# A change to a kernel

A Trainium2 kernel in raw Bass. Each change is traced through the code before it is run; then its result is given, and at the end why.

## The inputs

From the reference program:

~~~python
D_MODEL = 1024
BATCH = 1
SEQ = 512
DEPTH = 2
HEAD_DIM = 64
N_HEADS_A = D_MODEL // (2 * HEAD_DIM)
N_KV_GROUPS = 2
HEADS_PER_GROUP = N_HEADS_A // N_KV_GROUPS
A_WIDTH = N_HEADS_A * HEAD_DIM
KV_WIDTH = N_KV_GROUPS * HEAD_DIM
ROPE_DIM = HEAD_DIM // 4
ROPE_THETA = 500000.0
CMP_BLOCK = 32
CMP_STRIDE = 16
CMP_HIDDEN = 2 * HEAD_DIM
SEL_BLOCK = 64
SEL_TOPK = 16
WINDOW = 512
Q_CHUNK = 128
N_BRANCH = 3
CONV_WIDTH = 3
B_WIDTH = D_MODEL - A_WIDTH
P_IN = A_WIDTH + 6 * KV_WIDTH + N_BRANCH * N_HEADS_A + 3 * B_WIDTH
POOL_WINDOWS = (2, 4, 8, 16)
POOL_GROUP = D_MODEL // len(POOL_WINDOWS)
D_FF = 2816
N_EVEN = (DEPTH + 1) // 2
N_ODD = DEPTH // 2
EPS = 1e-6
NEG = -1e30
kernel_name = 'hybrid_nsa_shortconv_pool_macaron'
_drawn_inputs = setup_inputs
def setup_inputs(seed: int = 0) -> dict:
    key = jax.random.key(seed)
    ks = jax.random.split(key, 20)
    f32 = jnp.float32
    def nrm(k, shape, fan_in):
        return jax.random.normal(k, shape, f32) * (fan_in ** -0.5)
    def gain(k, shape):
        return 1.0 + 0.02 * jax.random.normal(k, shape, f32)
    x = jax.random.normal(ks[0], (BATCH, SEQ, D_MODEL), f32)
    positions = jnp.broadcast_to(jnp.arange(SEQ, dtype=jnp.int32), (BATCH, SEQ))
    return {
        'x': x,
        'positions': positions,
        'ffn_norm': gain(ks[1], (DEPTH, 2, D_MODEL)),
        'ffn_w_gate': nrm(ks[2], (DEPTH, 2, D_MODEL, D_FF), D_MODEL),
        'ffn_w_up': nrm(ks[3], (DEPTH, 2, D_MODEL, D_FF), D_MODEL),
        'ffn_w_down': nrm(ks[4], (DEPTH, 2, D_FF, D_MODEL), D_FF),
        'mix_norm': gain(ks[5], (DEPTH, D_MODEL)),
        'hyb_w_in': nrm(ks[6], (N_EVEN, D_MODEL, P_IN), D_MODEL),
        'hyb_q_norm': gain(ks[7], (N_EVEN, HEAD_DIM)),
        'hyb_k_norm': gain(ks[8], (N_EVEN, N_BRANCH, HEAD_DIM)),
        'hyb_cmp_pos': 0.02 * jax.random.normal(ks[9], (N_EVEN, 2, CMP_BLOCK, HEAD_DIM), f32),
        'hyb_cmp_w1': nrm(ks[10], (N_EVEN, 2, CMP_BLOCK * HEAD_DIM, CMP_HIDDEN), CMP_BLOCK * HEAD_DIM),
        'hyb_cmp_w2': nrm(ks[11], (N_EVEN, 2, CMP_HIDDEN, HEAD_DIM), CMP_HIDDEN),
        'hyb_conv_w': nrm(ks[12], (N_EVEN, CONV_WIDTH, B_WIDTH), CONV_WIDTH),
        'hyb_w_out': nrm(ks[13], (N_EVEN, A_WIDTH + B_WIDTH, D_MODEL), A_WIDTH + B_WIDTH),
        'pool_w': nrm(ks[14], (N_ODD, len(POOL_WINDOWS), POOL_GROUP, POOL_GROUP), POOL_GROUP),
        'pool_scale': 0.5 + 0.05 * jax.random.normal(ks[15], (N_ODD, D_MODEL), f32),
    }
def setup_inputs(seed=0):
    import zlib
    import numpy as np
    out = dict(_drawn_inputs(seed))
    spreads = {}
    factors = {'ffn_norm': 3.444,
     'hyb_q_norm': 8.0,
     'hyb_k_norm': 8.0,
     'hyb_cmp_pos': 8.0,
     'pool_scale': 8.0}
    for name, (base, spread) in spreads.items():
        noise = np.random.default_rng([zlib.crc32(name.encode()), seed]).standard_normal(out[name].shape)
        drawn = base * np.exp(spread * noise) if base else spread * noise
        out[name] = jnp.asarray(drawn.astype(out[name].dtype))
    for name, factor in factors.items():
        out[name] = (out[name] * factor).astype(out[name].dtype)
    return out
~~~

## The kernel

This version passes the check below. Parts that the changes do not touch are left out, as marked.

~~~python
from contextlib import ExitStack
import numpy as np
import concourse.bass as bass
from concourse import mybir
F32 = mybir.dt.float32
F32R = mybir.dt.float32r
BF16 = mybir.dt.bfloat16
I32 = mybir.dt.int32
ALU = mybir.AluOpType
ACT = mybir.ActivationFunctionType
AX_X = mybir.AxisListType.X
P = 128
T = 512
# ... lines 14 to 18 left out
DH = 64
HEADS = 8
NQ = 4
NC = 31
NCP = 32
# ... lines 24 to 39 left out
U_GROUP = (U_TAIL + 2, U_TAIL + 4, U_TAIL + 6, U_TAIL + 7)
# ... lines 41 to 68 left out
LAST_P = 24
OUT_AFTER = ((0, 1), (2, 3), (4, 5), (6, 7))
OUT_PARTS = ((0, 2), (2, 4), (4, 6), (6, 7), (7, 8))
R_FFN, R_MIX, R_PSC, R_CONV, R_QN, R_KN, R_POS, N_ROWS = 0, 32, 48, 56, 68, 69, 72, 104
# ... lines 73 to 76 left out
N_CONST = 770
# ... lines 78 to 101 left out
        for at, many in ((0, w), (N_BAND, counts)):
            c[:, N_CONST + at + BAND_AT[g]:N_CONST + at + BAND_AT[g] + P - 1 + w] = inside / many - (later == 0)
    return c
def circle_parts():
    out, rest = [], 2 * np.pi
    for bits in (9, 20):
        part = np.floor(rest * 2.0 ** bits) / 2.0 ** bits
# ... lines 109 to 113 left out
def at_least(eng, sem, value):
    if isinstance(value, int) and value <= 0:
        return
    eng.wait_ge(sem, value)
def build(nc, A, out):
    with ExitStack() as ctx:
        def sb(name, shape, dt=F32, where=ctx):
            return where.enter_context(nc.sbuf_tensor(name, shape, dt))
        def sem(name):
            return ctx.enter_context(nc.semaphore(name))
        consts = sb("consts", [P, N_CONST])
# ... lines 125 to 129 left out
        with ExitStack() as before_output:
            xg_hi = sb("xg_hi", [P, KD * T], F32R, before_output)
        out_rows = sb("out_rows", [P, NQ, D])
        xg_lo = sb("xg_lo", [P, KD * T], F32R)
# ... lines 134 to 149 left out
        eps_col = sb("eps_col", [P, 1])
        with ExitStack() as once:
            x_in = sb("x_in", [P, NQ, D], F32, once)
            rows = sb("rows", [N_ROWS, P], F32, once)
            pos_i = sb("pos_i", [1, T], I32, once)
            pos_f = sb("pos_f", [1, T], F32, once)
        with ExitStack() as ffn_ctx:
            act_hi = sb("act_hi", [P, KF * T], F32R, ffn_ctx)
            act_lo = sb("act_lo", [P, KF * T], F32R, ffn_ctx)
        with ExitStack() as mix_ctx:
            def mb(name, shape, dt=F32):
                return sb(name, shape, dt, mix_ctx)
            qf = mb("qf", [P, NQ * T])
            q_parts = mb("q_parts", [P, 2, T], F32R)
            k_hi = mb("k_hi", [P, 2, 2, T], F32R)
# ... lines 165 to 180 stand in the diff
            hid_hi = mb("hid_hi", [P, 2, DH], F32R)
            hid_lo = mb("hid_lo", [P, 2, DH], F32R)
            kcv = mb("kcv", [P, 2, DH])
            kcm = mb("kcm", [P, 2, DH])
# ... lines 185 to 190 stand in the diff
            sq_tiles = sb("sq_tiles", [P, KD, T], F32, pool_ctx)
        ps_s = ctx.enter_context(nc.psum_tensor("ps_s", [P, 4, T], F32))
        ps_y = ctx.enter_context(nc.psum_tensor("ps_y", [P, 2, T], F32))
        ps_stat = ctx.enter_context(nc.psum_tensor("ps_stat", [P, T], F32))
        ps_aux = ctx.enter_context(nc.psum_tensor("ps_aux", [P, T], F32))
# ... lines 196 to 228 left out
        aux_free = sem("aux_free")
# ... lines 230 to 246 left out
        m1_ready = sem("m1_ready")
        rope_ready = sem("rope_ready")
# ... lines 249 to 255 stand in the diff
        w2_hi_ready = sem("w2_hi_ready")
        w2_lo_ready = sem("w2_lo_ready")
# ... lines 258 to 276 left out
        c_exp_done = sem("c_exp_done")
        c_sum_step = sem("c_sum_step")
# ... lines 279 to 288 stand in the diff
        band_landed = sem("band_landed")
        band_zeroed = sem("band_zeroed")
# ... lines 291 to 297 left out
        ident = consts[:, C_ID:C_ID + P]
        ones = consts[:, C_ONE:C_ONE + P]
        block_ones = consts[:, C_BLK:C_BLK + P]
        rot = consts[:, C_ROT:C_ROT + P]
        freq = consts[:, C_FREQ:C_FREQ + 1]
        def tile_of(tensor, d):
            return tensor[:, bass.ds(d * T, T)]
        turned_banks = [ps_y[:, 0, :], ps_y[:, 1, :], ps_stat[:, :], ps_s[:, 3, :], ps_s[:, 1, :], ps_aux[:, :],
                        ps_y[:, 0, :], ps_y[:, 1, :]]
        squared_tokens = [work[:, 0, :], work[:, 1, :], *(scratch[:, i, :] for i in range(4)), rstd[:, :], cos_t[:, 0:T]]
        def square_of(d):
# ... lines 309 to 318 stand in the diff
            return scratch[:, 2 * (s % 4) - 4:2 * (s % 4) - 2, :].rearrange("p b k -> p (b k)")
        def f32(ap):
            return ap.bitcast(F32)
        late_banks = [ps_stat[:, :], ps_y[:, 0, :], ps_y[:, 1, :], ps_aux[:, :]]
        z_banks = [[ps_s[:, b, :] for b in range(NQ)], late_banks]
        band_banks = [ps_s[:, 1, :], ps_s[:, 2, :], ps_s[:, 3, :], ps_aux[:, :], ps_stat[:, :], ps_y[:, 0, :], ps_y[:, 1, :],
                      ps_s[:, 1, :]]
        def band(g, b):
            width = min(T, b * P + P - 1 + WINDOWS[g]) - b * P
            if b:
                return consts[:, C_BAND + BAND_AT[g]:C_BAND + BAND_AT[g] + width]
# ... lines 330 to 334 left out
        def _(sp):
# ... lines 336 to 357 left out
            def load_vectors():
                sp.dma_start(consts[:, P:N_CONST], A["consts"][:, P:N_CONST]).then_inc(const_landed, 16)
# ... lines 360 to 382 left out
            def load_bands():
# ... lines 384 to 386 left out
                sp.dma_start(consts[:, C_BAND:C_BAND + N_BAND], A["consts"][:, N_CONST:early]).then_inc(band_landed, 16)
                sp.dma_start(cos_t[:, 0:BAND_AT[3]], A["consts"][:, early:early + BAND_AT[3]]).then_inc(band_landed, 16)
                sp.dma_start(sin_t[:, 0:N_BAND - BAND_AT[3]],
                             A["consts"][:, early + BAND_AT[3]:early + N_BAND]).then_inc(band_landed, 16)
# ... lines 391 to 426 left out
            for first, end in OUT_PARTS:
                sp.wait_ge(out_copied, end)
                sp.dma_start(out[0, :, first * P:end * P].rearrange("(q p) f -> p q f", p=P),
                             out_rows[:, :, first * P:end * P]).then_inc(out_stored, 16)
            sp.wait_ge(out_stored, 16 * len(OUT_PARTS))
        @block.tensor
        def _(pe):
            mm = nc.tensor.matmul
            def three(bank, hi, lo, x_hi, x_lo, first, last, **kw):
                mm(bank, hi, x_hi, start=first, stop=False, **kw)
                mm(bank, hi, x_lo, start=False, stop=False, **kw)
                return mm(bank, lo, x_hi, start=False, stop=last, **kw)
# ... lines 439 to 446 left out
            def first_unit():
                for place, k in enumerate(FIRST_ORDER):
# ... lines 449 to 461 left out
                    last_mm = mm(ps_s[:, 0, :], lo, tile_of(xg_hi, k), start=False, stop=place == KD - 1)
                last_mm.then_inc(unit_done, 1)
            def unit(n, i, bank, x_hi, x_lo, k0=0, first=True, last=True, version=None, midway=None):
                pe.wait_ge(lo_ready, n + 1 + 4 * i)
                order = range(BLOCKS[n]) if version is None else tile_order(version)
                for place, k in enumerate(order):
# ... lines 468 to 471 left out
                    last_mm = three(bank, w_hi[:, n % 2, k * P:(k + 1) * P], w_lo[:, n % 2, k * P:(k + 1) * P],
# ... lines 473 to 501 left out
            def first_pair(n):
                pe.wait_ge(lo_ready, n + 2)
                pe.wait_ge(x_ready, KD * 5 + 2)
                for k in range(KD):
                    pe.wait_ge(xg_lo_ready, KD * XG_OF[5] + k + 1)
                    for m in range(2):
                        last_mm = three(ps_s[:, 2 * m, :], w_hi[:, (n + m) % 2, k * P:(k + 1) * P], w_lo[:, (n + m) % 2, k * P:(k + 1) * P],
# ... lines 509 to 511 left out
            def spread_rstd():
                pe.wait_ge(const_landed, 16)
                pe.wait_ge(diag_ready, 1)
                for q in range(NQ):
                    last_mm = mm(ps_stat[:, q * P:(q + 1) * P], ones, work2[:, q * P:(q + 1) * P], start=True, stop=True)
# ... lines 517 to 549 left out
            def turn_x(q, tiles):
                pe.wait_ge(x_landed[NQ * (tiles[0] // 4) + q], 16)
                for d in tiles:
# ... lines 553 to 556 left out
                    turned = nc.tensor.transpose(turned_banks[d][:, q * P:(q + 1) * P], x_in[:, q, d * P:(d + 1) * P], ident)
                    if q == NQ - 1:
                        turned.then_inc(x_turned, 1)
# ... lines 560 to 567 left out
            def aux_start(name, i=0):
                pe.wait_ge(aux_free, AUX.index(name) + i)
            def head_stat(name, tile, i=0):
                pe.wait_ge(head_sq, head_tiles(name) + i)
                pe.wait_ge(ms_ready, STATS.index(name) + i)
                mm(ps_stat[:, :], block_ones, tile, start=True, stop=True).then_inc(stat_done, 1)
            def rotate(name, slot_, i=0):
                aux_start("rot_" + name, i)
                pe.wait_ge(gained, head_tiles(name) + i)
                mm(ps_aux[:, :], rot, work[:, slot_, :], start=True, stop=True).then_inc(aux_done, 1)
# ... lines 578 to 584 left out
            def compress(c):
# ... lines 586 to 588 left out
                for h in range(2):
                    n = U_W1 + 2 * c + h
                    pe.wait_ge(lo_ready, n + 1)
                    for k in range(KD):
                        at = (h * KD + k) * 2 * NCP
                        b_hi, b_lo = (pt_b[:, c, part + at:part + at + 2 * NCP].unsqueeze(1).to_broadcast([P, 4, 2 * NCP])
                                      for part in (0, 2 * T))
                        last_mm = three(ps_s[:, p % 4, 0:8 * NCP],
                                        w_hi[:, n % 2, k * P:(k + 1) * P], w_lo[:, n % 2, k * P:(k + 1) * P],
                                        b_hi, b_lo, h == 0 and k == 0, h == 1 and k == KD - 1)
                    last_mm.then_inc(unit_done, 1)
# ... lines 600 to 632 left out
            for c in range(2):
                pe.wait_ge(hid_lo_ready, c + 1)
                last_mm = three(ps_aux[:, c * 2 * NCP:(c + 1) * 2 * NCP], w2_hi[:, c, :], w2_lo[:, c, :],
                                hid_hi[:, c, :], hid_lo[:, c, :], True, True)
            last_mm.then_inc(aux_done, 1)
            def kc_stat():
                pe.wait_ge(head_sq, head_tiles("kc"))
                pe.wait_ge(ms_ready, STATS.index("kc"))
                mm(ps_stat[:, 0:2 * NCP], block_ones, kcm[:, 0, :], start=True, stop=True).then_inc(stat_done, 1)
            def kc_rotate():
                aux_start("rot_kc")
                pe.wait_ge(gained, head_tiles("kc"))
                mm(ps_aux[:, 0:2 * NCP], rot, kcv[:, 0, :], start=True, stop=True).then_inc(aux_done, 1)
            def vc_turn():
                aux_start("t_vc")
                for g in range(2):
                    t = nc.tensor.transpose(ps_aux[0:NCP, g * DH:(g + 1) * DH], kcv[0:DH, 1, g * NCP:(g + 1) * NCP],
                                            ident[0:DH, 0:DH])
                t.then_inc(aux_done, 1)
            def scores(j, s):
# ... lines 653 to 656 left out
                at_least(pe, exp_done, 8 * j + s - 1)
                query = q_parts[:, g, c * P:(c + 1) * P]
                wide = max(width, 2 * P)
                for br in range(2):
                    bank = ps_s[:, 2 * (s % 2) + br, :]
                    mm(bank[:, 0:wide], query, k_hi[:, br, g, 0:wide], start=True, stop=False)
                    mm(bank[:, c * P:width], ident_b[:, :], mask_b[:, 0:P], start=False, stop=False)
                    last_mm = mm(bank[:, 0:wide], query, k_lo[:, br, g, 0:wide], start=False, stop=True)
                last_mm.then_inc(qk_done, 1)
# ... lines 666 to 672 stand in the diff
                    mm(bank, query, kc_hi[:, g, :], start=True, stop=False)
                    mm(bank, ident_b[:, :], mask_b[:, P + c * NCP:P + (c + 1) * NCP], start=False, stop=False)
                    last_mm = mm(bank, query, kc_lo[:, g, :], start=False, stop=True)
                last_mm.then_inc(c_qk_done, 1)
            def turn_c(j, g):
                pe.wait_ge(c_p_scaled, 2 * j + g + 1)
                for c in range(NQ):
                    t = nc.tensor.transpose(ps_stat[0:NCP, c * P:(c + 1) * P], prob_c[:, c, :], ident)
                t.then_inc(c_pt_done, 1)
# ... lines 682 to 688 stand in the diff
                        t = nc.tensor.transpose(ps_y[:, br, k * P:(k + 1) * P], prob_of(s)[:, at:at + P], ident)
# ... lines 690 to 708 stand in the diff
                    if not (last and s + 2 >= 8):
                        scores(j, s + 2)
                    if first and s == 3:
                        pe.wait_ge(probs_zeroed, 1)
                    if s % 2 and not (first and s == 1):
# ... lines 714 to 717 left out
                    if s in (3, 7) and not (last and s == 7):
# ... lines 719 to 730 left out
            pe.wait_ge(aux_free, len(AUX))
# ... lines 732 to 742 left out
            def from_attention(d):
                n = U_OUT + d
                for k in range(4):
                    last_mm = three(ps_s[:, 2 + d % 2, :], w_hi[:, n % 2, k * P:(k + 1) * P],
                                    w_lo[:, n % 2, k * P:(k + 1) * P],
                                    tile_of(xg_hi, k), tile_of(xg_lo, k), False, k == 3)
                last_mm.then_inc(unit_done, 1)
# ... lines 750 to 752 left out
            pe.wait_ge(o_lo_ready, 16)
# ... lines 754 to 765 left out
            def mix(g, b, k):
                n, bank = U_GROUP[g], z_banks[g // 2][b][:, g % 2 * 2 * P:(g % 2 + 1) * 2 * P]
# ... lines 768 to 772 left out
            def mix_group(g):
                pe.wait_ge(lo_ready, U_GROUP[g] + 1)
                pe.wait_ge(xg_lo_ready, KD * XG_OF[4] + 2 * g + 2)
                for b in range(NQ):
                    for k in range(2):
                        last_mm = mix(g, b, k)
                last_mm.then_inc(unit_done, 1)
            def token_sums():
                pe.wait_ge(ss_step, KD * 5)
                pe.wait_ge(sq_ready, KD * 4)
                for b in range(NQ):
                    mm(ps_aux[:, b:b + 1], ss[:, b * P:(b + 1) * P], one_col, start=True, stop=False)
                    last_mm = mm(ps_aux[:, b:b + 1], square_of(KD - 1)[:, b * P:(b + 1) * P], one_col, start=False, stop=True)
                last_mm.then_inc(stat_done, 1)
            def band_product(d):
                g, bank = d // 2, band_banks[d]
# ... lines 789 to 797 left out
                for b in range(NQ):
                    cols_ = band(g, b)
                    last_mm = mm(bank[:, b * P:b * P + cols_.shape[1]], z_t[:, b, d * P:(d + 1) * P], cols_, start=False,
                                 stop=b == NQ - 1)
                last_mm.then_inc(band_done, 1)
# ... lines 803 to 834 left out
        def _(act):
            def copy(dst, src):
                return nc.scalar.copy(dst, src)
# ... lines 838 to 851 left out
            def sums_high(version):
                act.wait_ge(ss_step, KD * (version + 1))
                copy(ss_parts[:, 0, :], ss[:, :]).then_inc(ss_hi_ready, 1)
# ... lines 855 to 860 left out
            def up(ffn, b, i, first=False):
                for u in range(4):
# ... lines 863 to 871 left out
                    else:
                        act.wait_ge(a_ready, KF * ffn + f + 1)
                        copy(tile_of(act_hi, f), work[:, u // 2, :]).then_inc(act_hi_ready, 1)
# ... lines 875 to 882 left out
            def square_tokens(h, q):
                act.wait_ge(x_landed[NQ * h + q], 16)
                at = NQ * h + q
                nc.scalar.activation(squared_tokens[at], x_in[:, q, h * T:(h + 1) * T], ACT.Square,
                                     accum_out=sums_t[:, at:at + 1]).then_inc(token_sq, 1)
# ... lines 888 to 921 left out
            def rope_tables():
                act.wait_ge(const_landed, 16)
                copy(ones_r[:, :], ones)
                copy(ident_b[:, :], ident).then_inc(consts_cast, 1)
                copy(mask_b[:, :], consts[:, C_MASK:C_CMASK + NQ * NCP]).then_inc(consts_cast, 1)
# ... lines 927 to 932 left out
            act.dma_start(consts[:, 0:P], A["consts"][:, 0:P]).then_inc(ident_landed, 16)
# ... lines 934 to 936 left out
            act.wait_ge(aux_free, 1)
# ... lines 938 to 951 left out
            def split_keys(br):
                act.wait_ge(rope_ready, head_tiles("ks") + br)
                for g in range(2):
                    for h in range(2):
                        last = copy(k_hi[h * DH:(h + 1) * DH, br, g, :], work[g * DH:(g + 1) * DH, br, :])
                last.then_inc(k_hi_ready, 1)
            def odd_keys(c):
                act.wait_ge(pair_step, c + 1)
# ... lines 960 to 968 stand in the diff
            def tanh(c):
                act.wait_ge(gelu_in, c + 1)
                nc.scalar.activation(hid[:, 1, c, :], hid[:, 1, c, :], ACT.Tanh, scale=0.7978845608028654).then_inc(gelu_tanh, 1)
            def split_hidden(c):
                act.wait_ge(hid_ready, c + 1)
                copy(hid_hi[:, c, :], hid[:, 0, c, :]).then_inc(hid_hi_ready, 1)
            def kc_square():
                square_in = kcv[:, 0, :]
                act.wait_ge(aux_free, AUX.index("w2") + 1)
                nc.scalar.activation(kcm[:, 0, :], square_in, ACT.Square).then_inc(head_sq, 1)
            def kc_split():
                act.wait_ge(rope_ready, head_tiles("kc"))
                for g in range(2):
# ... lines 982 to 988 stand in the diff
            act.wait_ge(proj_scaled, 1)
            square("ks", sq[:, :], work[:, 0, :])
# ... lines 991 to 996 left out
            copy(w2_hi[:, :, :], w2_raw[:, :, :, :].rearrange("p c g d -> p c (g d)")).then_inc(w2_hi_ready, 1)
# ... lines 998 to 1002 left out
            odd_keys(1)
# ... lines 1004 to 1013 stand in the diff
            nc.scalar.activation(gate[:, 0, :], ps_aux[:, 0:NQ * 24], ACT.Exp, scale=-1.0).then_inc(gate_exp, 1)
# ... lines 1015 to 1020 left out
            def split_query(j, g):
                act.wait_ge(rope_ready, head_tiles("q0" if isinstance(j, int) and j == 0 else "q3"))
                at_least(act, qk_done, 8 * j - 4 + 4 * g)
                rows_ = slice(g * DH, (g + 1) * DH)
                copy(q_parts[rows_, g, :], qf[rows_, bass.ds(j * T, T)]).then_inc(qp_hi_ready, 1)
            def project_four(b, i):
                for u in range(4):
# ... lines 1028 to 1046 left out
                    if u == 3:
                        act.wait_ge(ob_ready, b + i + 1)
                        copy(tile_of(ob_hi, b + i), work2[:, :]).then_inc(ob_hi_ready, 1)
            with act.Fori(0, 3) as i:
                project_four(0, i)
            def exps(j, s):
# ... lines 1053 to 1056 left out
                for br in range(2):
                    last = nc.scalar.activation(prob_of(s)[:, br * T:br * T + width], ps_s[:, 2 * (s % 2) + br, 0:width],
                                                ACT.Exp, bias=small[:, s % 2, br:br + 1], scale=DH ** -0.5,
                                                accum_out=small[:, s % 2, 2 + br:3 + br])
                last.then_inc(exp_done, 1)
            def exps_c(j, g):
                act.wait_ge(c_negmax_ready, 2 * j + g + 1)
                for c in range(NQ):
                    last = nc.scalar.activation(prob_c[:, c, :], ps_stat[:, c * NCP:(c + 1) * NCP], ACT.Exp,
# ... lines 1066 to 1082 stand in the diff
                g, c = pair // 2, pair % 2
                rows_ = slice(g * DH, (g + 1) * DH)
                copy(xg_hi[rows_, bass.ds(j * T + c * 2 * P, 2 * P)],
                     ps_aux[rows_, c * 2 * P:(c + 1) * 2 * P]).then_inc(o_hi_ready, 1)
            def attend(j, first=False, last=False):
                for s in range(8):
# ... lines 1089 to 1099 stand in the diff
                        split_query(j + 1, s // 4)
                    if first and s == 3:
# ... lines 1102 to 1104 left out
            attend(0, first=True)
            with act.Fori(1, 3) as j:
# ... lines 1107 to 1113 stand in the diff
                if d < KD - 1:
                    take_x(2, d, R_FFN + 8 if d >= LATE else None)
# ... lines 1116 to 1141 left out
            nc.scalar.activation(root_t, ps_aux[:, 0:NQ], ACT.Sqrt, scale=1.0 / D, bias=eps_col[:, :]).then_inc(ms_ready, 1)
# ... lines 1143 to 1154 left out
        def _(dve):
# ... lines 1156 to 1163 left out
            def split(n, i=0):
                dve.wait_ge(hi_ready, n + 1 + 4 * i)
                size = BLOCKS[n] * P
                tt(w_lo[:, n % 2, 0:size], raw[:, n % 4, 0:size], f32(w_hi[:, n % 2, 0:size]),
                   ALU.subtract).then_inc(lo_ready, 1)
            def sums_low(version):
                dve.wait_ge(ss_hi_ready, SUMS_OF[version])
                tt(ss_parts[:, 1, :], ss[:, :], f32(ss_parts[:, 0, :]), ALU.subtract).then_inc(ss_lo_ready, 1)
# ... lines 1172 to 1176 left out
            def xg_low(version, d, gain):
                place = tile_order(2).index(d) if version == 2 else d
                dve.wait_ge(xg_hi_ready, KD * XG_OF[version] + place + 1)
                stt(tile_of(xg_lo, d), tile_of(x_t, d), cols[:, bass.ds(gain + d, 1)], f32(tile_of(xg_hi, d)),
                    ALU.mult, ALU.subtract).then_inc(xg_lo_ready, 1)
            def up(ffn, version, b, i, first=False):
                for u in range(4):
                    n, f = U_FFN[ffn] + 4 * b + u, 2 * (b + i) + u // 2
                    if first and u < 2:
                        if u == 0:
                            split(n + 3)
                            if version == 0:
                                dve.wait_ge(stat_done, 1)
                                nc.vector.tensor_copy(rstd[:, :], ps_stat[:, :]).then_inc(root_ready, 1)
# ... lines 1191 to 1198 left out
                    else:
# ... lines 1200 to 1205 left out
                        tt(tile_of(act_lo, f), a, f32(tile_of(act_hi, f)), ALU.subtract).then_inc(act_lo_ready, 1)
# ... lines 1207 to 1227 left out
            def first_low(d):
                dve.wait_ge(xg_hi_ready, FIRST_ORDER.index(d) + 1)
                stt(tile_of(xg_lo, d), turned_banks[d] if d else tile_of(x_t, 0), cols[:, R_FFN + d:R_FFN + d + 1], f32(tile_of(xg_hi, d)),
                    ALU.mult, ALU.subtract).then_inc(xg_lo_ready, 1)
            def first_rstd():
# ... lines 1233 to 1241 left out
                for q in range(NQ):
                    last = ts(work2[:, q * P:(q + 1) * P], ident, rstd_t[:, q:q + 1], None, ALU.mult)
                last.then_inc(diag_ready, 1)
            def positions():
                dve.wait_ge(aux_done, AUX.index("rows") + 1)
                nc.vector.tensor_copy(cols[:, R_MIX:N_ROWS], ps_aux[:, R_MIX:N_ROWS]).then_inc(aux_free, 1)
            def run_ffn(ffn, version, version_out, gain):
# ... lines 1249 to 1259 left out
                if version == 0:
                    dve.wait_ge(const_landed, 16)
                    dve.wait_ge(aux_done, AUX.index("pos") + 1)
                    ts(ang, ps_aux[:, :], freq, None, ALU.mult).then_inc(aux_free, 1)
# ... lines 1264 to 1274 left out
            nc.vector.tensor_copy(cols[:, 0:R_MIX], ps_aux[:, 0:R_MIX]).then_inc(aux_free, 1)
# ... lines 1276 to 1285 left out
            def scaled(n, p, dst, src_rows=slice(0, P), i=0):
                dve.wait_ge(unit_done, n + 1 + 4 * i)
                bank = ps_y[:, 0, :] if p == LAST_P else ps_s[:, p % 4, :]
                tt(dst, bank[src_rows, :], rstd[src_rows, :], ALU.mult).then_inc(proj_scaled, 1)
# ... lines 1290 to 1292 left out
            def rope(name, dst, i=0):
                dve.wait_ge(aux_done, AUX.index("rot_" + name) + 1 + i)
                dve.wait_ge(m1_ready, head_tiles(name) + i)
                tt(dst, ps_aux[:, :], sin_t[:, 0:T], ALU.mult).then_inc(aux_free, 1)
                dve.wait_ge(aux_free, AUX.index("rot_" + name) + 1 + i)
                tt(dst, dst, m1[:, :], ALU.add).then_inc(rope_ready, 1)
            def keys_low(br):
                dve.wait_ge(k_hi_ready, br + 1)
                for g in range(2):
                    rows_ = slice(g * DH, (g + 1) * DH)
                    for h in range(2):
# ... lines 1304 to 1312 stand in the diff
                for g in range(2):
                    rows_ = slice(g * DH, (g + 1) * DH)
# ... lines 1315 to 1325 left out
            def gelu_result(c):
# ... lines 1327 to 1331 left out
                tt(hid_lo[:, c, :], x, f32(hid_hi[:, c, :]), ALU.subtract).then_inc(hid_lo_ready, 1)
# ... lines 1333 to 1350 left out
            scaled(U_MIX + 4, 4, vt[:, :])
            rope("kw", work[:, 1, :])
# ... lines 1353 to 1363 stand in the diff
            gates_in = gate[:, 1, :]
            dve.wait_ge(gate_exp, 1)
            ts(gates_in, gate[:, 0, :], 1.0, None, ALU.add).then_inc(aux_free, 1)
            dve.wait_ge(aux_free, AUX.index("t_gates") + 1)
            then(nc.vector.reciprocal(gates_in, gates_in))
            cmp_gates = gate[:, 1, 0:24].rearrange("p (h b) -> p h b", b=3)[:, :, 0]
            then(ts(cmp_gates, cmp_gates, consts[:, C_VALID:C_VALID + 1], None, ALU.mult))
# ... lines 1371 to 1378 left out
            tt(w2_lo[:, :, :], w2_raw[:, :, :, :].rearrange("p c g d -> p c (g d)"), f32(w2_hi[:, :, :]),
               ALU.subtract).then_inc(w2_lo_ready, 1)
            def query_low(j, g):
                dve.wait_ge(qp_hi_ready, 2 * j + g + 1)
                rows_, other = slice(g * DH, (g + 1) * DH), slice((1 - g) * DH, (2 - g) * DH)
                tt(q_parts[other, g, :], qf[rows_, bass.ds(j * T, T)], f32(q_parts[rows_, g, :]),
                   ALU.subtract).then_inc(qp_lo_ready, 1)
            def project_four(b, i, extra=None):
# ... lines 1387 to 1391 left out
                for u in range(4):
# ... lines 1393 to 1419 left out
                    if u == 3:
# ... lines 1421 to 1431 left out
                        tt(tile_of(ob_lo, j), work2[:, :], f32(tile_of(ob_hi, j)), ALU.subtract).then_inc(ob_lo_ready, 1)
# ... lines 1433 to 1436 left out
            def compressed():
                dve.wait_ge(aux_done, AUX.index("w2") + 1)
                tt(kcv[:, :, :].rearrange("p a b -> p (a b)"), ps_aux[:, 0:4 * NCP], ones[:, :],
                   ALU.mult).then_inc(aux_free, 1)
# ... lines 1441 to 1443 left out
            def kc_rope():
# ... lines 1445 to 1447 left out
                for g in range(2):
                    part = slice(g * NCP, (g + 1) * NCP)
                    s_at = sin_t[:, :].rearrange("p (n e) -> p n e", e=16)[:, 1:NCP + 1, 15]
                    last = tt(kc[:, part], ps_aux[:, part], s_at, ALU.mult)
                    if g == 0:
                        last.then_inc(dve_step, 1)
                        steps[0] += 1
                last.then_inc(aux_free, 1)
                dve.wait_ge(dve_step, steps[0])
                dve.wait_ge(aux_free, AUX.index("rot_kc") + 1)
                tt(kc, kc, kcm[:, 1, :], ALU.add).then_inc(rope_ready, 1)
            def kc_low():
# ... lines 1460 to 1467 stand in the diff
                m = small[:, s % 2, :]
                dve.wait_ge(qk_done, 8 * j + s + 1)
# ... lines 1470 to 1472 left out
            def maxima_c(j, g):
                dve.wait_ge(c_qk_done, 2 * j + g + 1)
                nc.vector.reduce_max(small_c[:, 4, :], ps_stat[:, 0:NQ * NCP].rearrange("p (c n) -> p c n", n=NCP),
# ... lines 1476 to 1478 left out
            def scales_c(j, g):
                dve.wait_ge(c_exp_done, 2 * j + g + 1)
                nc.vector.reciprocal(small_c[:, 2, :], small_c[:, 1, :]).then_inc(c_sum_step, 1)
# ... lines 1482 to 1490 stand in the diff
                dve.wait_ge(exp_done, 8 * j + s + 1)
                nc.vector.reciprocal(m[:, 4:6], m[:, 2:4]).then_inc(sum_step, 1)
                dve.wait_ge(sum_step, 8 * j + s + 1)
                for br in range(2):
                    p = prob_of(s)[:, br * T:br * T + (c + 1) * P]
# ... lines 1496 to 1509 stand in the diff
                g, c = pair // 2, pair % 2
                rows_, at = slice(g * DH, (g + 1) * DH), bass.ds(j * T + c * 2 * P, 2 * P)
                tt(xg_lo[rows_, at], ps_aux[rows_, c * 2 * P:(c + 1) * 2 * P], f32(xg_hi[rows_, at]),
                   ALU.subtract).then_inc(o_lo_ready, 1)
            def attend(j, first=False, last=False):
                for s in range(8):
                    if not (last and s == 7):
                        maxima(j, s + 1)
# ... lines 1518 to 1527 stand in the diff
                        scales_c(j, s // 4)
                    if s in (3, 7) and not last:
                        query_low(j + 1, s // 4)
                    if first and s == 3:
# ... lines 1532 to 1535 left out
            attend(0, first=True)
            with dve.Fori(1, 3) as j:
# ... lines 1538 to 1544 stand in the diff
                dve.wait_ge(unit_done, U_OUT + d + 1)
                tt(tile_of(x_t, d), ps_s[:, 2 + d % 2, :], tile_of(x_t, d), ALU.add).then_inc(x_ready, 1)
# ... lines 1547 to 1552 left out
            def add_down(n, d):
                dve.wait_ge(unit_done, n + 1)
                stt(tile_of(x_t, d), ps_y[:, d % 2, :], 0.5, tile_of(x_t, d), ALU.mult, ALU.add).then_inc(x_ready, 1)
# ... lines 1556 to 1588 left out
        def _(pool):
# ... lines 1590 to 1605 left out
            def cosine(name, slot_, i=0):
                pool.wait_ge(gained, head_tiles(name) + i)
                at_least(pool, rope_ready, head_tiles(name) - 1 + i)
                tt(m1[:, :], work[:, slot_, :], cos_t[:, 0:T], ALU.mult).then_inc(m1_ready, 1)
            nc.gpsimd.memset(sin_t[:, T:TE], 0.0)
            then(nc.gpsimd.memset(cos_t[:, T:TE], 0.0))
            pool.wait_ge(aux_free, AUX.index("pos") + 1)
# ... lines 1613 to 1622 left out
            def blocks(c):
# ... lines 1624 to 1627 left out
                for g in range(2):
                    for a in range(2):
                        at = R_POS + 16 * c + 8 * a
                        tt(dst[:, g, 8 * a:8 * a + 8, :], e[:, g, :, a:a + NCP, 0],
                           cols[:, at:at + 8].unsqueeze(2).to_broadcast([P, 8, NCP]), ALU.add).then_inc(blk_step, 1)
            def blocks_low(c):
                pool.wait_ge(blk_step, 4 * (c + 1))
                pool.wait_ge(blk_hi_ready, c + 1)
                tt(pt_b[:, c, 2 * T:4 * T], qf[:, c * 2 * T:(c + 1) * 2 * T], f32(pt_b[:, c, 0:2 * T]),
                   ALU.subtract).then_inc(blk_lo_ready, 1)
# ... lines 1638 to 1646 left out
            for g in range(2):
                part = slice(g * NCP, (g + 1) * NCP)
                c_at = cos_t[:, :].rearrange("p (n e) -> p n e", e=16)[:, 1:NCP + 1, 15]
                last = tt(kcm[:, 1, part], kcv[:, 0, part], c_at, ALU.mult)
            last.then_inc(m1_ready, 1)
# ... lines 1652 to 1661 stand in the diff
                tt(prob_c[:, :, :], prob_c[:, :, :], small_c[:, 3, :].unsqueeze(2).to_broadcast([P, NQ, NCP]),
                   ALU.mult).then_inc(c_p_scaled, 1)
# ... lines 1664 to 1688 left out
~~~

## The check

Each version is built for the chip and then run in the instruction-level simulator with its race detector on. The run must end, and the outputs must be finite and agree with the reference within bounds. A version can fail by a data race, a semaphore race, a deadlock, NaN or inf, wrong values, a read of memory that it has not written, or a refusal by the build. The simulator fills memory that was never written with NaN and refuses most reads of bytes that still belong to an earlier tile.

## Change 1, to the kernel above

~~~diff
--- before.py
+++ after.py
@@ -165,16 +165,13 @@
             k_lo = mb("k_lo", [P, 2, 2, T], F32R)
             kc_hi = mb("kc_hi", [P, 2, NCP], F32R)
             kc_lo = mb("kc_lo", [P, 2, NCP], F32R)
-            v_hi = mb("v_hi", [P, 2, NQ * P], F32R)
-            v_lo = mb("v_lo", [P, 2, NQ * P], F32R)
-            vc_hi = mb("vc_hi", [NCP, P], F32R)
-            vc_lo = mb("vc_lo", [NCP, P], F32R)
+            v_t = mb("v_t", [P, 2, NQ * P])
+            vc_t = mb("vc_t", [NCP, P])
             ob_hi = mb("ob_hi", [P, 4 * T], F32R)
             ob_lo = mb("ob_lo", [P, 4 * T], F32R)
             prob = mb("prob", [P, 2, PW])
-            pt_b = mb("pt_b", [P, 2, 4 * T], F32R)
             prob_c = mb("prob_c", [P, NQ, NCP])
-            ptc = mb("ptc", [NCP, 2, T], F32R)
+            ptc = mb("ptc", [NCP, T])
             m1 = mb("m1", [P, T])
             vt = mb("vt", [P, T])
             hid = mb("hid", [P, 2, 2, DH])
@@ -185,6 +182,10 @@
             gate = mb("gate", [P, 2, NQ * 24])
             small = mb("small", [P, 2, 10])
             small_c = mb("small_c", [P, 5, NQ])
+            with ExitStack() as blocks_ctx:
+                pt_b = sb("pt_b", [P, 2, 4 * T], F32R, blocks_ctx)
+            pt_even = mb("pt_even", [P, 2, 2, 2, P])
+            pt_odd = mb("pt_odd", [P, 2, 4, 2, P])
             w2_hi, w2_lo = (q_parts[:, i, 0:2 * P].rearrange("p (c d) -> p c d", c=2) for i in range(2))
         with ExitStack() as pool_ctx:
             z_t = sb("z_t", [P, NQ, D], F32, pool_ctx)
@@ -249,7 +250,6 @@
         dve_step = sem("dve_step")
         k_hi_ready = sem("k_hi_ready")
         k_lo_ready = sem("k_lo_ready")
-        v_hi_ready = sem("v_hi_ready")
         blk_step = sem("blk_step")
         blk_hi_ready = sem("blk_hi_ready")
         blk_lo_ready = sem("blk_lo_ready")
@@ -279,10 +279,8 @@
         c_scale_ready = sem("c_scale_ready")
         c_p_scaled = sem("c_p_scaled")
         c_pt_done = sem("c_pt_done")
-        c_pt_hi_ready = sem("c_pt_hi_ready")
-        c_pt_lo_ready = sem("c_pt_lo_ready")
-        pt_hi_ready = sem("pt_hi_ready")
-        pt_lo_ready = sem("pt_lo_ready")
+        c_pt_ready = sem("c_pt_ready")
+        pt_ready = sem("pt_ready")
         pv_done = sem("pv_done")
         o_hi_ready = sem("o_hi_ready")
         o_lo_ready = sem("o_lo_ready")
@@ -309,10 +307,8 @@
             return scratch[:, 1 - d % 2, :]
         def head_tiles(name):
             return STATS.index(name) - STATS.index("ks") + 1
-        def turned_parts(slot_):
-            if slot_:
-                return pt_b[:, 0, :], pt_b[:, 1, :]
-            return xg_hi[:, 4 * T:8 * T], xg_lo[:, 4 * T:8 * T]
+        def turned(slot_):
+            return pt_odd[:, :, :, :, :] if slot_ else pt_even[:, :, :, :, :]
         def prob_of(s):
             if s % 4 < 2:
                 return prob[:, s % 4, :]
@@ -666,7 +662,7 @@
             def scores_c(j, g):
                 pe.wait_ge(qp_lo_ready, 2 * j + g + 1)
                 if g or not isinstance(j, int):
-                    pe.wait_ge(c_pt_lo_ready, 2 * j + g)
+                    pe.wait_ge(c_pt_ready, 2 * j + g)
                 for c in range(NQ):
                     bank = ps_stat[:, c * NCP:(c + 1) * NCP]
                     query = q_parts[:, g, c * P:(c + 1) * P]
@@ -682,7 +678,7 @@
             def turn(j, s):
                 c = s % 4
                 pe.wait_ge(scale_ready, 8 * j + s + 1)
-                at_least(pe, pt_lo_ready, 8 * j + s)
+                at_least(pe, pt_ready, 8 * j + s)
                 for br in range(2):
                     for k in range(c + 1):
                         at = br * T + k * P
@@ -690,19 +686,17 @@
                 t.then_inc(pt_done, 1)
             def values(j, pair):
                 j, pair = j + pair // 4, pair % 4
-                pe.wait_ge(pt_lo_ready, 8 * j + 2 * pair + 2)
+                pe.wait_ge(pt_ready, 8 * j + 2 * pair + 2)
                 bank = ps_aux[:, (pair % 2) * 2 * P:(pair % 2 + 1) * 2 * P]
                 half_pair = pair % 2
-                p_hi, p_lo = turned_parts(pair % 2)
+                probs = turned(pair % 2)
                 queries = slice(pair % 2 * 2 * P, (pair % 2 + 1) * 2 * P)
-                pe.wait_ge(c_pt_lo_ready, 2 * j + pair // 2 + 1)
-                three(bank, vc_hi[:, :], vc_lo[:, :], ptc[:, 0, queries], ptc[:, 1, queries], True, False)
+                pe.wait_ge(c_pt_ready, 2 * j + pair // 2 + 1)
+                mm(bank, vc_t[:, :], ptc[:, queries], start=True, stop=False)
                 for br in range(2):
                     for k in range(2 * half_pair + 2):
-                        at = (br * 4 + k) * 2 * P
-                        last_mm = three(bank, v_hi[:, br, k * P:(k + 1) * P], v_lo[:, br, k * P:(k + 1) * P],
-                                        p_hi[:, at:at + 2 * P], p_lo[:, at:at + 2 * P],
-                                        False, br == 1 and k == 2 * half_pair + 1)
+                        last_mm = mm(bank, v_t[:, br, k * P:(k + 1) * P], probs[:, br, k, :, :], start=False,
+                                     stop=br == 1 and k == 2 * half_pair + 1)
                 last_mm.then_inc(pv_done, 1)
             def attend(j, first=False, last=False):
                 for s in range(8):
@@ -960,9 +954,9 @@
                 act.wait_ge(proj_scaled, 3 + c)
                 e = prob[:, c, :].rearrange("p (g t) -> p g t", g=2)
                 copy(e[DH:P, :, 0:T - 1], e[0:DH, :, 1:T]).then_inc(odd_ready, 1)
-            def split_values(br):
+            def take_values(br):
                 act.wait_ge(aux_done, AUX.index("t_vs") + br + 1)
-                copy(v_hi[:, br, :], ps_aux[:, :]).then_inc(v_hi_ready, 1)
+                copy(v_t[:, br, :], ps_aux[:, :]).then_inc(aux_free, 1)
             def split_blocks(c):
                 act.wait_ge(blk_step, 4 * (c + 1))
                 copy(pt_b[:, c, 0:2 * T], qf[:, c * 2 * T:(c + 1) * 2 * T]).then_inc(blk_hi_ready, 1)
@@ -982,7 +976,7 @@
                     last = copy(kc_hi[:, g, :], kcv[:, 0, g * NCP:(g + 1) * NCP])
                 last.then_inc(kc_hi_ready, 1)
                 act.wait_ge(aux_done, AUX.index("t_vc") + 1)
-                copy(vc_hi[:, :], ps_aux[0:NCP, 0:P]).then_inc(v_hi_ready, 1)
+                copy(vc_t[:, :], ps_aux[0:NCP, 0:P]).then_inc(aux_free, 1)
             sums_high(1)
             split(U_MIX + 2)
             root("x1", D)
@@ -1004,10 +998,10 @@
             split(U_W1)
             split_keys(1)
             split_blocks(0)
-            split_values(0)
+            take_values(0)
             split(U_W1 + 1)
             split_blocks(1)
-            split_values(1)
+            take_values(1)
             split(U_W1 + 2)
             split(U_W1 + 3)
             act.wait_ge(aux_done, AUX.index("t_gates") + 1)
@@ -1066,17 +1060,17 @@
                                                 bias=small_c[:, 0, c:c + 1], scale=DH ** -0.5,
                                                 accum_out=small_c[:, 1, c:c + 1])
                 last.then_inc(c_exp_done, 1)
-            def split_c(j, g):
+            def take_c(j, g):
                 act.wait_ge(c_pt_done, 2 * j + g + 1)
-                copy(ptc[:, 0, :], ps_stat[0:NCP, :]).then_inc(c_pt_hi_ready, 1)
-            def split_probs(j, s):
+                copy(ptc[:, :], ps_stat[0:NCP, :]).then_inc(c_pt_ready, 1)
+            def take_probs(j, s):
                 j, s = j + s // 8, s % 8
                 c = s % 4
                 pair = s // 2
                 act.wait_ge(pt_done, 8 * j + s + 1)
-                p_hi = turned_parts(pair % 2)[0].rearrange("p (b k h q) -> p b k h q", b=2, k=4, h=2)
-                copy(p_hi[:, :, 0:c + 1, c % 2, :],
-                     ps_y[:, :, 0:(c + 1) * P].rearrange("p b (k q) -> p b k q", q=P)).then_inc(pt_hi_ready, 1)
+                probs = turned(pair % 2)
+                copy(probs[:, :, 0:c + 1, c % 2, :],
+                     ps_y[:, :, 0:(c + 1) * P].rearrange("p b (k q) -> p b k q", q=P)).then_inc(pt_ready, 1)
             def split_output(j, pair):
                 j, pair = j + pair // 4, pair % 4
                 act.wait_ge(pv_done, 4 * j + pair + 1)
@@ -1089,11 +1083,11 @@
                     if s % 2 == 0 and not (first and s <= 2):
                         split_output(j, (s - 4) // 2)
                     if not (first and s == 0):
-                        split_probs(j, s - 1)
+                        take_probs(j, s - 1)
                     if not (last and s == 7):
                         exps(j, s + 1)
                     if s in (2, 6):
-                        split_c(j, s // 4)
+                        take_c(j, s // 4)
                     if s in (0, 4) and not (first and s == 0):
                         exps_c(j, s // 4)
                     if s in (3, 7) and not last:
@@ -1107,7 +1101,7 @@
                 attend(j)
             attend(3, last=True)
             split_output(3, 2)
-            split_probs(3, 7)
+            take_probs(3, 7)
             split_output(3, 3)
             for d in range(KD):
                 split(U_OUT + d + 2)
@@ -1304,9 +1298,6 @@
                         last = tt(k_lo[h * DH:(h + 1) * DH, br, g, :], work[rows_, br, :], f32(k_hi[rows_, br, g, :]),
                                   ALU.subtract)
                 last.then_inc(k_lo_ready, 1)
-            def values_low(br):
-                dve.wait_ge(v_hi_ready, br + 1)
-                tt(v_lo[:, br, :], ps_aux[:, :], f32(v_hi[:, br, :]), ALU.subtract).then_inc(aux_free, 1)
             def pairs_of(n, p, c):
                 dve.wait_ge(unit_done, n + 1)
                 e = prob[:, c, :].rearrange("p (g t) -> p g t", g=2)
@@ -1353,11 +1344,9 @@
             split(U_W1)
             dve.wait_ge(aux_done, AUX.index("t_vs") + 1)
             scaled(U_MIX + 5, 5, vt[:, :])
-            values_low(0)
             split(U_W1 + 1)
             dve.wait_ge(aux_done, AUX.index("t_vw") + 1)
             scaled(U_MIX + 6, 6, vt[:, :])
-            values_low(1)
             split(U_W1 + 2)
             keys_low(0)
             split(U_W1 + 3)
@@ -1460,8 +1449,6 @@
                 dve.wait_ge(kc_hi_ready, 1)
                 tt(kc_lo[:, :, :].rearrange("p a b -> p (a b)"), kcv[:, 0, :],
                    f32(kc_hi[:, :, :].rearrange("p a b -> p (a b)")), ALU.subtract).then_inc(kc_ready, 1)
-                dve.wait_ge(v_hi_ready, 3)
-                tt(vc_lo[:, :], ps_aux[0:NCP, 0:P], f32(vc_hi[:, :]), ALU.subtract).then_inc(aux_free, 1)
             def maxima(j, s):
                 j, s = j + s // 8, s % 8
                 width = (s % 4 + 1) * P
@@ -1482,9 +1469,6 @@
                 dve.wait_ge(c_sum_step, 2 * j + g + 1)
                 gates_c = gate[:, 1, :].rearrange("p (c x) -> p c x", c=NQ)[:, :, bass.ds(j * 3 + g * 12, 1)]
                 tt(small_c[:, 3, :].unsqueeze(2), small_c[:, 2, :].unsqueeze(2), gates_c, ALU.mult).then_inc(c_scale_ready, 1)
-            def probs_c_low(j, g):
-                dve.wait_ge(c_pt_hi_ready, 2 * j + g + 1)
-                tt(ptc[:, 1, :], ps_stat[0:NCP, :], f32(ptc[:, 0, :]), ALU.subtract).then_inc(c_pt_lo_ready, 1)
             def scales(j, s):
                 g, c = s // 4, s % 4
                 m = small[:, s % 2, :]
@@ -1496,14 +1480,6 @@
                     last = ts(p, p, m[:, 4 + br:5 + br],
                               gate[:, 1, bass.ds(j * 3 + c * 24 + g * 12 + 1 + br, 1)], ALU.mult, ALU.mult)
                 last.then_inc(scale_ready, 1)
-            def probs_low(j, s):
-                j, s = j + s // 8, s % 8
-                c, pair = s % 4, s // 2
-                dve.wait_ge(pt_hi_ready, 8 * j + s + 1)
-                p_hi, p_lo = (x.rearrange("p (b k h q) -> p b k h q", b=2, k=4, h=2)[:, :, 0:c + 1, c % 2, :]
-                              for x in turned_parts(pair % 2))
-                tt(p_lo, ps_y[:, :, 0:(c + 1) * P].rearrange("p b (k q) -> p b k q", q=P), f32(p_hi),
-                   ALU.subtract).then_inc(pt_lo_ready, 1)
             def output_low(j, pair):
                 j, pair = j + pair // 4, pair % 4
                 dve.wait_ge(o_hi_ready, 4 * j + pair + 1)
@@ -1518,10 +1494,6 @@
                     scales(j, s)
                     if s % 2 == 0 and not (first and s <= 2):
                         output_low(j, (s - 4) // 2)
-                    if not (first and s == 0):
-                        probs_low(j, s - 1)
-                    if s in (2, 6):
-                        probs_c_low(j, s // 4)
                     if s in (0, 4) and not (first and s == 0):
                         maxima_c(j, s // 4)
                     if s in (1, 5) and not (first and s == 1):
@@ -1538,7 +1510,6 @@
                 attend(j)
             attend(3, last=True)
             output_low(3, 2)
-            probs_low(3, 7)
             output_low(3, 3)
             for d in range(KD):
                 split(U_OUT + d + 2)
@@ -1652,10 +1623,9 @@
             cosine("q3", 0)
             pool.wait_ge(unit_done, U_OUT)
             for slot_ in range(2):
-                for part in turned_parts(slot_):
-                    zeros = part.rearrange("p (b k h q) -> p b k h q", b=2, k=4, h=2)[:, :, 2 * slot_ + 1, 0, :]
-                    last = tt(zeros, consts[:, 0:2 * P].rearrange("p (b q) -> p b q", b=2),
-                              consts[:, 0:2 * P].rearrange("p (b q) -> p b q", b=2), ALU.subtract)
+                zeros = turned(slot_)[:, :, 2 * slot_ + 1, 0, :]
+                last = tt(zeros, consts[:, 0:2 * P].rearrange("p (b q) -> p b q", b=2),
+                          consts[:, 0:2 * P].rearrange("p (b q) -> p b q", b=2), ALU.subtract)
             last.then_inc(probs_zeroed, 1)
             with pool.Fori(0, 8) as head:
                 pool.wait_ge(c_scale_ready, head + 1)
~~~

### Trace

1. The diff, in its order.
- Allocations: `v_hi/v_lo`, `vc_hi/vc_lo` become `v_t`, `vc_t` (F32); `ptc` becomes `[NCP, T]`; `pt_b` moves into `blocks_ctx`, which closes before `pt_even` and `pt_odd` are allocated.
- Semaphores: `v_hi_ready` is dropped; `c_pt_ready` and `pt_ready` replace the hi/lo pairs.
- `turned_parts` becomes `turned`.
- PE: `scores_c`, `turn` and `values` wait on the new semaphores; `values` uses one F32 product per block.
- ACT: `take_values` and the `vc_t` copy increment `aux_free`; `take_c` and `take_probs` increment `c_pt_ready` and `pt_ready`.
- DVE: `values_low`, the `vc_lo` line, `probs_c_low` and `probs_low` are removed.
- Pool: zeros go into the new tiles.

2. Does the overlay of `pt_even`/`pt_odd` on `pt_b` fit and stay ordered? `pt_b` is 2·2048·4 = 16384 B per partition. `pt_even` is 2·2·2·128·4 = 4096 B and `pt_odd` is 8192 B, 12288 B in all. Readers of `pt_b` are the `compress` products on PE. Pool writes zeros after `pool.wait_ge(unit_done, U_OUT)`, past the W1 units. ACT's first write is `take_probs(0, 0)`, behind `pt_done`, whose transposes PE issues after `compress`; the Trainium skill's TensorE page says matmuls complete in program order. Closed.

3. Is every element of the new tiles written before it is read? Slot 0, pair 0: s=0 writes k=0,h=0; s=1 writes k=0..1,h=1; the zero goes to k=1,h=0. `values` reads k=0..1, both h. Slot 1: s=2 writes k=0..2,h=0; s=3 writes k=0..3,h=1; the zero is k=3,h=0. `probs_zeroed` is awaited at `first and s == 3`. Later trips leave the zeros alone. Complete.

4. Are the new operands legal? `vc_t` with `ptc[:, queries]` is [32,128] by [32,256]; `v_t` block is [128,128] and `probs[:, br, k, :, :]` is [128,2,128], 256 columns into a 256-column bank slice. `compress` already feeds a 3-D moving operand to a flat output. All three products are F32 on both sides. The local `turned =` in `turn_x` stays inside that function. Legal.

5. Does moving `aux_free` to ACT break its count? Each AUX use in the mixer passes `aux_start`, waiting for the preceding count, and each increment follows its own `aux_done`. So increments from ACT and DVE are chained through PE: t_vs is freed after ACT's copy has read `ps_aux`. DVE still waits `aux_done` for t_vs and t_vw before rewriting `vt`. `pe.wait_ge(aux_free, len(AUX))` covers `v_t` and `vc_t` before attention. The count is unchanged.

6. Is the reuse of `ps_y` and the turned tiles guarded? `turn(j, s)` waits `pt_ready >= 8j+s`, so ACT has read step s-1. ACT rewrites slot 0 with `take_probs(4)` at trip 5, after `split_output(0)` at trip 4 waited `pv_done >= 1`. Slot 1: `take_probs(6)` at trip 7 follows `split_output(1)` at trip 6. At j+1, trip 1 writes slot 0 after trip 0 waited for pair 2. These hold. `ptc` is written by `take_c` at trips 2 and 6; at 6 pairs 0 and 1 have passed `pv_done`, at the next trip 2 pair 3 has. Guarded as well.

7. Which waits left with `probs_low`? The old `values(j, pair)` waited `pt_lo_ready >= 8j+2*pair+2`, incremented by DVE's `probs_low(2*pair+1)` in DVE trip s=2*pair+2. In that trip the order was `maxima(s+1)`, `scales(s)`, `output_low((s-4)//2)` = `output_low(pair-1)`, then `probs_low(s-1)`. So the old wait also covered DVE's read of `ps_aux` in `output_low(pair-1)`. The new wait, `pt_ready >= 8j+2*pair+2`, is met by ACT's `take_probs`, which follows only ACT's `split_output(pair-1)`.

8. Does another PE wait order `output_low(pair-1)` before `values(pair)`? Take j=1, pair=1. DVE trip 4: `maxima(5)`, `scales(4)`, `output_low(1, 0)`, which reads `ps_aux[0:64, 0:256]` after `o_hi_ready >= 5`. PE runs `values(1, 1)`, on the schedule matching ACT's and DVE's output steps, at trip 5. It writes `ps_aux[:, 256:512]`, the same 2 KiB bank.
PE's waits until then: `turn(1, 4)` needs `scale_ready >= 13`, which DVE gives in `scales(4)`, just before `output_low`. `scores(1, 7)` needs `exp_done >= 14`, exps of step 5, needing `maxima(5)`, also earlier in DVE trip 4. `pt_ready >= 12` and `c_pt_ready >= 3` are ACT increments. None follows `output_low(1, 0)`.
If `turn(1, 5)` came before `values`, `scale_ready >= 14` from DVE trip 5 would order it. The call lines 714 to 717 are left out; the first of them stands under `if s % 2 and not (first and s == 1):`, directly after the `probs_zeroed` wait, which is where the values call belongs, ahead of any unconditional `turn`. The unseen line is the only doubt here.

9. Do the bytes themselves overlap? Pair p and p-2 share a half. `output_low(p-2)` is in DVE trip 2p, before `scales(2p+2)`, which `turn` at trip 2p+2 awaited. Same half is ordered. Only the bank is shared unordered. The Trainium skill's PSUM page says that two engines on one bank and quadrant collide whatever the columns, reads against TensorE writes included. Rows 0..63 lie in quadrants that the 128-row product also writes.

10. The same gap lets ACT's `split_output(pair)` read the bank beside `output_low(pair-1)`: its `pv_done` wait now carries no DVE order. In the last trips `output_low(3, 2)` stands unordered against the product of pair 3 likewise.

11. Weighing. Space, shapes, zeros, counts and progress hold; removed waits took no partner that would leave an engine stuck. The remaining fault is the PSUM bank conflict on `ps_aux` between PE `values(pair)` and DVE `output_low(pair-1)`. Typical timing may separate them, yet no printed semaphore does. The forecast is a race report on that bank; a pass would need an order in the left-out lines.

Verdict before the run: it fails with a data race (chance of passing: 30 in 100).

### Result

The version failed with a data race.

~~~text
PsumBankConflict: PSUM bank conflict (core 0): PE WRITE(ps_aux) and the earlier DVE READ(ps_aux) both use PSUM bank 7, partitions 0-31, and nothing orders them: the earlier instruction is DVE instruction #366 and engine PE is only synchronized with DVE instructions through #365.
Prior Instruction I-6259 : DVE TensorTensor wait:S[o_hi_ready]>=1 out=[dt.float32r@xg_lo_set:[[4096, 64], [1, 256]]] in=[dt.float32@ps_aux_set:[[512, 64], [1, 256]], dt.float32@xg_hi_set:[[4096, 64], [1, 256]]] op=AluOpType.subtract  update:S[o_lo_ready]++1
Current Instruction I-1793 :  PE Matmult wait:S[c_pt_ready]>=1 out=[dt.float32@ps_aux_set+256:[[512, 128], [1, 256]]] in=[dt.float32@ptc_set+256:[[512, 32], [1, 256]], dt.float32@vc_t_set:[[128, 32], [1, 128]]] start_tensor_calc=True stop_tensor_calc=False tile_size=(32, 128) tile_position=(0, 0) 
~~~

## Trying a fix

Steps 7 and 8 found this fault. The message's DVE read of `ps_aux` columns 0..255, I-6259, is `output_low(0, 0)`; PE's write at offset 256, I-1793, is `values(0, 1)`. Both use bank 7. The removed `pt_lo_ready` wait supplied the order; `values` must wait on `o_lo_ready`.

~~~diff
--- before.py
+++ after.py
@@ -688,4 +688,5 @@
                 j, pair = j + pair // 4, pair % 4
                 pe.wait_ge(pt_ready, 8 * j + 2 * pair + 2)
+                at_least(pe, o_lo_ready, 4 * j + pair)
                 bank = ps_aux[:, (pair % 2) * 2 * P:(pair % 2 + 1) * 2 * P]
                 half_pair = pair % 2
~~~

Before product 4j+pair, every earlier `output_low` has now finished, so the bank is quiet; `pv_done` carries that order to ACT's `split_output` as well, in the last trips too. The awaited read needs only the earlier product, `maxima` and `scales`, as under the old wait, so no deadlock is expected. Later increments of `o_lo_ready` follow this product and race with no wait. The risk left is a second lost order hidden behind left-out lines. Chance of passing: 86 in 100.

The patched version passed the check.

The run confirms the added order in the simulator; the patched version was not run on a chip. The awaited read needs more than the try lists: `output_low` waits on `o_hi_ready`, so it also needs ACT's `split_output` of the earlier pair, as it did under the old wait. The patch cures the fault: PE now waits for the DVE read before it writes the bank. It gives up only the overlap of a product with the preceding `output_low`, and keeps the whole change. The one wait also serves the last-trip product of pair 3, so no other printed place needs mending.

## Why change 1 failed

The rule is in the message and on the Trainium skill's PSUM page: engines must be kept apart by bank and quadrant, not by address. Before the change, DVE's `probs_low` stood after `output_low` in the same step, so its increment covered the read. On the chip such an overlap in time raises `PSUM_COLLISION`, and readers mostly get wrong data (not run).

The trace in hindsight. The forecast of the trace was right, and steps 7 and 8 decided it. Step 8 placed `values` from left-out lines; the result settles that no earlier PE wait orders the read. Step 2 names only the `compress` products as readers of `pt_b`; Pool's `blocks_low` reads it too, which did not decide the run.

Step 10 is false as a general claim: it looks at ACT's `pv_done` wait without the rest of ACT's stream. Where `split_output(pair)` runs in step 2*pair+4, it follows the `exps` of that step, issued in the step before, whose maxima DVE issues after `output_low(pair-1)`. That chain appears to order it, though the wait line inside `exps` is left out. At the very end the chain is missing. There `split_output(3, 2)` reads rows 64 to 127 and `output_low(3, 1)` rows 0 to 63, which are different quadrants. The claim does hold for `split_output(3, 3)`: it and `output_low(3, 2)` read the same rows of the bank. The last-trip product of pair 3, also in step 10, has the fault; the patched version's wait, 4·3+3 = 15, covers it, and through `pv_done` it covers `split_output(3, 3)` as well.

To carry over. When a removed engine step carried the increment another engine waited on, list every earlier access that the wait also covered, on the removed step's engine and through that engine's own waits, and look for another order for each; compare two engines' accesses to PSUM by bank and quadrant, not by columns.
